# Chunked attention core shared by GLA and retention: packed 64-column score tile, half-array score-value matmuls with swapped halves for odd heads, single-instruction masks

A Trainium2 kernel in Tile, reviewed for correctness before it was run.

## The reference

~~~python
import math
import jax, jax.numpy as jnp
from jax import lax
import numpy as np
D_MODEL = 1024
BATCH = 1
SEQ = 512
DEPTH = 2
F32 = jnp.float32
N_BRANCHES = 4
BRANCH_WIDTH = 512
NORM_EPS = 1e-6
CHUNK = 64
GLA_HEADS = 4
GLA_DK = 64
GLA_DV = BRANCH_WIDTH // GLA_HEADS
GLA_KEY = GLA_HEADS * GLA_DK
GLA_RANK = 16
GLA_GATE_TEMP = 16.0
RET_HEADS = 4
RET_DK = 64
RET_DV = BRANCH_WIDTH // RET_HEADS
RET_KEY = RET_HEADS * RET_DK
ROPE_BASE = 10000.0
LRU_BLOCKS = 8
LRU_BLOCK_DIM = BRANCH_WIDTH // LRU_BLOCKS
CONV_WIDTH = 4
LRU_C = 8.0
S5_GROUP = 16
S5_GROUPS = BRANCH_WIDTH // S5_GROUP
S5_STATE = 64
S5_BLOCK = 128
IN_SIZES = (GLA_KEY, GLA_KEY, BRANCH_WIDTH, GLA_RANK, BRANCH_WIDTH,
            RET_KEY, RET_KEY, BRANCH_WIDTH, BRANCH_WIDTH,
            BRANCH_WIDTH, BRANCH_WIDTH,
            BRANCH_WIDTH, BRANCH_WIDTH)
IN_COLS = sum(IN_SIZES)
kernel_name = 'hybrid_gla_retnet_rglru_s5_gated_merge'
def rmsnorm(x, gain):
    xf = x.astype(F32)
    y = xf * lax.rsqrt(jnp.mean(xf * xf, axis=-1, keepdims=True) + NORM_EPS)
    return (y * gain.astype(F32)).astype(x.dtype)
def split_columns(proj):
    offsets, acc = [], 0
    for s in IN_SIZES[:-1]:
        acc += s
        offsets.append(acc)
    return jnp.split(proj, offsets, axis=-1)
def to_chunks(t, heads):
    b, s, w = t.shape
    return t.reshape(b, s // CHUNK, CHUNK, heads, w // heads).transpose(0, 3, 1, 2, 4)
def from_chunks(t):
    b, h, n, c, d = t.shape
    return t.transpose(0, 2, 3, 1, 4).reshape(b, n * c, h * d)
def scan_chunk_states(kv, decay):
    def step(state, inp):
        kv_n, dec_n = inp
        return state * dec_n + kv_n, state
    init = jnp.zeros(kv.shape[:2] + kv.shape[3:], F32)
    _, prev = lax.scan(step, init, (jnp.moveaxis(kv, 2, 0), jnp.moveaxis(decay, 2, 0)))
    return jnp.moveaxis(prev, 0, 2)
def gla_mix(q, k, v, lr, w_lr, b_lr, norm_gain):
    z = jnp.einsum('bsr,rk->bsk', lr.astype(F32), w_lr.astype(F32)) + b_lr.astype(F32)
    log_a = jax.nn.log_sigmoid(z) / GLA_GATE_TEMP
    qc = to_chunks(q.astype(F32), GLA_HEADS) * GLA_DK ** -0.5
    kc = to_chunks(k.astype(F32), GLA_HEADS)
    vc = to_chunks(v.astype(F32), GLA_HEADS)
    cum = jnp.cumsum(to_chunks(log_a, GLA_HEADS), axis=3)
    last = cum[..., -1:, :]
    q_dec = qc * jnp.exp(cum)
    k_dec = kc * jnp.exp(-cum)
    k_tail = kc * jnp.exp(last - cum)
    causal = jnp.tril(jnp.ones((CHUNK, CHUNK), dtype=bool))
    scores = jnp.where(causal, jnp.einsum('bhnid,bhnjd->bhnij', q_dec, k_dec), 0.0)
    o = jnp.einsum('bhnij,bhnjv->bhniv', scores, vc)
    kv = jnp.einsum('bhncd,bhncv->bhndv', k_tail, vc)
    s_prev = scan_chunk_states(kv, jnp.exp(last[..., 0, :])[..., None])
    o = o + jnp.einsum('bhncd,bhndv->bhncv', q_dec, s_prev)
    o = o * lax.rsqrt(jnp.mean(o * o, axis=-1, keepdims=True) + NORM_EPS)
    o = o * norm_gain.astype(F32).reshape(GLA_HEADS, 1, 1, GLA_DV)
    return from_chunks(o)
def rotary(t):
    s, d = t.shape[1], t.shape[-1]
    half = d // 2
    inv = ROPE_BASE ** (-jnp.arange(half, dtype=F32) / half)
    ang = jnp.arange(s, dtype=F32)[:, None] * inv[None, :]
    cos = jnp.cos(ang)[None, :, None, :]
    sin = jnp.sin(ang)[None, :, None, :]
    t1, t2 = t[..., :half], t[..., half:]
    return jnp.concatenate([t1 * cos - t2 * sin, t1 * sin + t2 * cos], axis=-1)
def retention_mix(q, k, v, gn_gain, gn_bias):
    b, s, _ = q.shape
    n = s // CHUNK
    qr = rotary(q.astype(F32).reshape(b, s, RET_HEADS, RET_DK)).reshape(b, s, RET_KEY)
    kr = rotary(k.astype(F32).reshape(b, s, RET_HEADS, RET_DK)).reshape(b, s, RET_KEY) * RET_DK ** -0.5
    qc = to_chunks(qr, RET_HEADS)
    kc = to_chunks(kr, RET_HEADS)
    vc = to_chunks(v.astype(F32), RET_HEADS)
    log_gamma = jnp.log1p(-jnp.exp2(-5.0 - jnp.arange(RET_HEADS, dtype=F32)))
    pos = jnp.arange(CHUNK, dtype=F32)
    rel = pos[:, None] - pos[None, :]
    intra = jnp.where(rel >= 0, jnp.exp(jnp.maximum(rel, 0.0)[None] * log_gamma[:, None, None]), 0.0)
    scores = jnp.einsum('bhnid,bhnjd->bhnij', qc, kc) * intra[:, None]
    o = jnp.einsum('bhnij,bhnjv->bhniv', scores, vc)
    k_w = jnp.exp((CHUNK - 1.0 - pos)[None, :] * log_gamma[:, None])
    kv = jnp.einsum('bhncd,hc,bhncv->bhndv', kc, k_w, vc)
    chunk_decay = jnp.broadcast_to(jnp.exp(CHUNK * log_gamma)[None, :, None, None, None], (1, RET_HEADS, n, 1, 1))
    s_prev = scan_chunk_states(kv, chunk_decay)
    q_w = jnp.exp((pos + 1.0)[None, :] * log_gamma[:, None])
    o = o + jnp.einsum('bhncd,bhndv,hc->bhncv', qc, s_prev, q_w)
    mean = jnp.mean(o, axis=-1, keepdims=True)
    var = jnp.mean(jnp.square(o - mean), axis=-1, keepdims=True)
    o = (o - mean) * lax.rsqrt(var + NORM_EPS)
    o = o * gn_gain.astype(F32).reshape(RET_HEADS, 1, 1, RET_DV) + gn_bias.astype(F32).reshape(RET_HEADS, 1, 1, RET_DV)
    return from_chunks(o)
def linear_combine(left, right):
    a1, b1 = left
    a2, b2 = right
    return a1 * a2, a2 * b1 + b2
def rglru_mix(x, conv_w, conv_b, w_a, b_a, w_x, b_x, lam):
    b, s, w = x.shape
    xf = x.astype(F32)
    xc = lax.conv_general_dilated(xf, conv_w.astype(F32)[:, None, :], window_strides=(1,),
                                  padding=[(CONV_WIDTH - 1, 0)], dimension_numbers=('NWC', 'WIO', 'NWC'),
                                  feature_group_count=w) + conv_b.astype(F32)
    xb = xc.reshape(b, s, LRU_BLOCKS, LRU_BLOCK_DIM)
    r = jax.nn.sigmoid(jnp.einsum('bsni,nij->bsnj', xb, w_a.astype(F32)).reshape(b, s, w) + b_a.astype(F32))
    i = jax.nn.sigmoid(jnp.einsum('bsni,nij->bsnj', xb, w_x.astype(F32)).reshape(b, s, w) + b_x.astype(F32))
    log_a = -LRU_C * r * jax.nn.softplus(-lam.astype(F32))
    a = jnp.exp(log_a)
    gated = xc * i * jnp.sqrt(-jnp.expm1(2.0 * log_a))
    _, h = lax.associative_scan(linear_combine, (a, gated), axis=1)
    return h
def complex_linear_combine(left, right):
    ar1, ai1, br1, bi1 = left
    ar2, ai2, br2, bi2 = right
    return (ar1 * ar2 - ai1 * ai2, ar1 * ai2 + ai1 * ar2,
            ar2 * br1 - ai2 * bi1 + br2, ar2 * bi1 + ai2 * br1 + bi2)
def s5_scan(u, a_re, a_im, b_re, b_im, c_re, c_im, d, log_dt):
    b, s, w = u.shape
    a_re, a_im = a_re.astype(F32), a_im.astype(F32)
    b_re, b_im = b_re.astype(F32), b_im.astype(F32)
    c_re, c_im = c_re.astype(F32), c_im.astype(F32)
    step = jnp.exp(log_dt.astype(F32))[:, None]
    mag = jnp.exp(step * a_re)
    ab_re = mag * jnp.cos(step * a_im)
    ab_im = mag * jnp.sin(step * a_im)
    den = a_re * a_re + a_im * a_im
    f_re = ((ab_re - 1.0) * a_re + ab_im * a_im) / den
    f_im = (ab_im * a_re - (ab_re - 1.0) * a_im) / den
    bb_re = f_re[..., None] * b_re - f_im[..., None] * b_im
    bb_im = f_re[..., None] * b_im + f_im[..., None] * b_re
    d_g = d.astype(F32).reshape(S5_GROUPS, S5_GROUP)
    a_blk_re = jnp.broadcast_to(ab_re, (b, S5_BLOCK, S5_GROUPS, S5_STATE))
    a_blk_im = jnp.broadcast_to(ab_im, (b, S5_BLOCK, S5_GROUPS, S5_STATE))
    ub = jnp.moveaxis(u.astype(F32).reshape(b, s // S5_BLOCK, S5_BLOCK, S5_GROUPS, S5_GROUP), 1, 0)
    def block_step(carry, u_blk):
        h_re, h_im = carry
        bu_re = jnp.einsum('blgi,gpi->blgp', u_blk, bb_re)
        bu_im = jnp.einsum('blgi,gpi->blgp', u_blk, bb_im)
        bu_re = bu_re.at[:, 0].add(ab_re * h_re - ab_im * h_im)
        bu_im = bu_im.at[:, 0].add(ab_re * h_im + ab_im * h_re)
        _, _, hs_re, hs_im = lax.associative_scan(complex_linear_combine, (a_blk_re, a_blk_im, bu_re, bu_im), axis=1)
        y = (jnp.einsum('blgp,gip->blgi', hs_re, c_re) - jnp.einsum('blgp,gip->blgi', hs_im, c_im)
             + d_g * u_blk)
        return (hs_re[:, -1], hs_im[:, -1]), y
    init = (jnp.zeros((b, S5_GROUPS, S5_STATE), F32), jnp.zeros((b, S5_GROUPS, S5_STATE), F32))
    _, ys = lax.scan(block_step, init, ub)
    return jnp.moveaxis(ys, 0, 1).reshape(b, s, w)
def setup_inputs(seed: int = 0) -> dict:
    key = jax.random.key(seed)
    ks = jax.random.split(key, 32)
    def nrm(k, shape, scale):
        return scale * jax.random.normal(k, shape, F32)
    W = BRANCH_WIDTH
    a_pow = jax.random.uniform(ks[14], (DEPTH, W), F32, 0.9, 0.999)
    p = a_pow ** (1.0 / LRU_C)
    return {
        'x': nrm(ks[0], (BATCH, SEQ, D_MODEL), 1.0),
        'norm_gain': 1.0 + nrm(ks[1], (DEPTH, D_MODEL), 0.02),
        'w_in': nrm(ks[2], (DEPTH, D_MODEL, IN_COLS), D_MODEL ** -0.5),
        'gla_w_lr': nrm(ks[3], (DEPTH, GLA_RANK, GLA_KEY), GLA_RANK ** -0.5),
        'gla_b_lr': nrm(ks[4], (DEPTH, GLA_KEY), 0.1),
        'gla_norm_gain': 1.0 + nrm(ks[5], (DEPTH, W), 0.02),
        'ret_norm_gain': 1.0 + nrm(ks[6], (DEPTH, W), 0.02),
        'ret_norm_bias': nrm(ks[7], (DEPTH, W), 0.02),
        'lru_conv_w': nrm(ks[8], (DEPTH, CONV_WIDTH, W), CONV_WIDTH ** -0.5),
        'lru_conv_b': nrm(ks[9], (DEPTH, W), 0.02),
        'lru_w_a': nrm(ks[10], (DEPTH, LRU_BLOCKS, LRU_BLOCK_DIM, LRU_BLOCK_DIM), LRU_BLOCK_DIM ** -0.5),
        'lru_b_a': nrm(ks[11], (DEPTH, W), 0.02),
        'lru_w_x': nrm(ks[12], (DEPTH, LRU_BLOCKS, LRU_BLOCK_DIM, LRU_BLOCK_DIM), LRU_BLOCK_DIM ** -0.5),
        'lru_b_x': nrm(ks[13], (DEPTH, W), 0.02),
        'lru_lambda': jnp.log(p) - jnp.log1p(-p),
        's5_a_re': -0.5 + nrm(ks[15], (DEPTH, S5_GROUPS, S5_STATE), 0.01),
        's5_a_im': jnp.pi * jnp.arange(S5_STATE, dtype=F32) + nrm(ks[16], (DEPTH, S5_GROUPS, S5_STATE), 0.01),
        's5_b_re': nrm(ks[17], (DEPTH, S5_GROUPS, S5_STATE, S5_GROUP), (2.0 * S5_GROUP) ** -0.5),
        's5_b_im': nrm(ks[18], (DEPTH, S5_GROUPS, S5_STATE, S5_GROUP), (2.0 * S5_GROUP) ** -0.5),
        's5_c_re': nrm(ks[19], (DEPTH, S5_GROUPS, S5_GROUP, S5_STATE), (2.0 * S5_STATE) ** -0.5),
        's5_c_im': nrm(ks[20], (DEPTH, S5_GROUPS, S5_GROUP, S5_STATE), (2.0 * S5_STATE) ** -0.5),
        's5_d': nrm(ks[21], (DEPTH, W), 1.0),
        's5_log_dt': jax.random.uniform(ks[22], (DEPTH, S5_GROUPS), F32, math.log(0.001), math.log(0.1)),
        's5_glu_w': nrm(ks[23], (DEPTH, W, W), W ** -0.5),
        's5_glu_b': nrm(ks[24], (DEPTH, W), 0.02),
        'w_merge_gate': nrm(ks[25], (DEPTH, N_BRANCHES, D_MODEL, D_MODEL), D_MODEL ** -0.5),
        'w_branch': nrm(ks[26], (DEPTH, N_BRANCHES, W, D_MODEL), W ** -0.5),
        'w_out': nrm(ks[27], (DEPTH, D_MODEL, D_MODEL), D_MODEL ** -0.5),
        'final_norm_gain': 1.0 + nrm(ks[28], (D_MODEL,), 0.02),
    }
def reference(x, norm_gain, w_in, gla_w_lr, gla_b_lr, gla_norm_gain, ret_norm_gain, ret_norm_bias,
              lru_conv_w, lru_conv_b, lru_w_a, lru_b_a, lru_w_x, lru_b_x, lru_lambda,
              s5_a_re, s5_a_im, s5_b_re, s5_b_im, s5_c_re, s5_c_im, s5_d, s5_log_dt, s5_glu_w, s5_glu_b,
              w_merge_gate, w_branch, w_out, final_norm_gain):
    dt = x.dtype
    h = x
    for l in range(DEPTH):
        u = rmsnorm(h, norm_gain[l])
        proj = u @ w_in[l]
        (gq, gk, gv, glr, gg, rq, rk, rv, rg, lx, lg, su, sg) = split_columns(proj)
        o_gla = gla_mix(gq, gk, gv, glr, gla_w_lr[l], gla_b_lr[l], gla_norm_gain[l]).astype(dt) * jax.nn.silu(gg)
        o_ret = retention_mix(rq, rk, rv, ret_norm_gain[l], ret_norm_bias[l]).astype(dt) * jax.nn.silu(rg)
        o_lru = rglru_mix(lx, lru_conv_w[l], lru_conv_b[l], lru_w_a[l], lru_b_a[l], lru_w_x[l], lru_b_x[l],
                          lru_lambda[l]).astype(dt) * jax.nn.silu(lg)
        y5 = jax.nn.gelu(s5_scan(su, s5_a_re[l], s5_a_im[l], s5_b_re[l], s5_b_im[l], s5_c_re[l], s5_c_im[l],
                                 s5_d[l], s5_log_dt[l])).astype(dt)
        y5 = y5 * jax.nn.sigmoid(y5 @ s5_glu_w[l] + s5_glu_b[l])
        o_s5 = y5 * jax.nn.silu(sg)
        merged = jnp.zeros_like(h)
        for bi, o in enumerate((o_gla, o_ret, o_lru, o_s5)):
            gate = jax.nn.sigmoid(u @ w_merge_gate[l, bi])
            merged = merged + gate * (o @ w_branch[l, bi])
        h = h + merged @ w_out[l]
    return rmsnorm(h, final_norm_gain)
_drawn_inputs = setup_inputs
def setup_inputs(seed=0):
    import zlib
    import numpy as np
    out = dict(_drawn_inputs(seed))
    spreads = {}
    factors = {'gla_b_lr': 3.012,
     'gla_norm_gain': 6.135,
     'ret_norm_gain': 6.183,
     'ret_norm_bias': 6.395,
     'lru_b_a': 64.0,
     'lru_b_x': 64.0,
     's5_a_re': 64.0,
     's5_a_im': 51.728,
     's5_b_re': 64.0,
     's5_b_im': 64.0,
     's5_c_re': 64.0,
     's5_c_im': 64.0,
     's5_log_dt': 53.072,
     's5_glu_b': 64.0,
     'final_norm_gain': 7.514,
     'lru_conv_b': 3.381,
     's5_glu_w': 2.867}
    for name, (base, spread) in spreads.items():
        noise = np.random.default_rng([zlib.crc32(name.encode()), seed]).standard_normal(out[name].shape)
        drawn = base * np.exp(spread * noise) if base else spread * noise
        out[name] = __import__('jax').numpy.asarray(drawn.astype(out[name].dtype))
    for name, factor in factors.items():
        out[name] = (out[name] * factor).astype(out[name].dtype)
    return out
~~~

## The kernel before

This version passed the check below.

Parts that the change does not touch are left out, as marked.

~~~python
from contextlib import ExitStack
from math import factorial as fac
import numpy as np
import concourse.bacc as bacc
import concourse.bass as bass
import concourse.tile as tile
from concourse import mybir
from concourse.bass_utils import run_bass_kernel_spmd
F32 = mybir.dt.float32
F32R = mybir.dt.float32r
I32 = mybir.dt.int32
AF = mybir.ActivationFunctionType
ALU = mybir.AluOpType
ADD, SUB, MUL = ALU.add, ALU.subtract, ALU.mult
AX = mybir.AxisListType
DEPTH, T, D, W = 2, 512, 1024, 512
P, NT, KD, KW = 128, 4, 8, 4
EPS = 1e-6
HEADS, DK, DV = 4, 64, 128
GROUPS = 32
NE = 8
GAMMA = [1.0 - 2.0 ** (-5 - h) for h in range(HEADS)]
OFF = {}
# ... lines 24 to 28 left out
def chunk_plan():
# ... lines 30 to 65 left out
    win("sg", "c")
    plan.append(("b", "glu", 0))
    plan.append(("b", "glu", 256))
    merge(3)
    for j in range(2):
        w("out", j * 512)
    return plan
PLAN = chunk_plan()
NCH = len(PLAN)
PM = 3
S2B = 4
RAWB, WB, LA = 2, 4, 2
PER_TICK = 1
HP = 4000
PC = {}
# ... lines 81 to 85 left out
NPC = _o
def hybrid_kernel(tc, x, wch, wgv, pcols, wlr, lrubd, s5a, s5bc, s5d, gains, ident_d, smask_d, rmask_d, rope_d,
                  gtab_d, perm_d, out, dbg=None):
    nc = tc.nc
    act, dve, pool, pe, sp = nc.scalar, nc.vector, nc.gpsimd, nc.tensor, nc.sync
    es = ExitStack()
    cp = es.enter_context(tc.tile_pool(name="const", bufs=1))
    wp = es.enter_context(tc.tile_pool(name="wts", bufs=3))
    bp = es.enter_context(tc.tile_pool(name="big", bufs=1))
    sm = es.enter_context(tc.tile_pool(name="small", bufs=1))
    pm = es.enter_context(tc.tile_pool(name="pmain", bufs=PM, space=bass.MemoryType.PSUM))
    pp = es.enter_context(tc.tile_pool(name="psmall", bufs=8 - PM, space=bass.MemoryType.PSUM))
    dp = es.enter_context(tc.tile_pool(name="dram", bufs=1, space=bass.MemoryType.DRAM))
# ... lines 99 to 103 left out
    def big(tag, shape, dt=F32):
        return bp.tile(shape, dt, tag=tag, name=nm(tag))
    def s2(shape=(P, 512), dt=F32):
        return sm.tile(list(shape), dt, tag="s2", name=nm("s2"), bufs=S2B)
    def one(tag, shape, dt=F32, bufs=1):
        return sm.tile(list(shape), dt, tag=tag, name=nm(tag), bufs=bufs)
    def tiny(shape):
        return sm.tile(list(shape), F32, tag="tiny", name=nm("ty"), bufs=12)
    def psm(shape=(P, 512)):
        return pm.tile(list(shape), F32, tag="pm", name=nm("pm"))
    def pss(shape=(P, 512)):
        return pp.tile(list(shape), F32, tag="ps", name=nm("ps"))
    def const(shape, dt=F32):
        return cp.tile(list(shape), dt, name=nm("c"))
# ... lines 118 to 122 left out
    h_dram = dp.tile([T, D], F32, name="h_dram")
    HTAG = ("c4a", "c4b", "uc0", "uc1")
    def load_h(src, tt):
        t = big(HTAG[tt], [P, D])
        sp.dma_start(t, src[tt * P:(tt + 1) * P, :])
        return t
    def load_gain(i):
        t = big("S4", [P, D])
        sp.dma_start(t, gains[i:i + 1, :].to_broadcast([P, D]))
        return t
    neghalf = const([P, 4])
    dve.memset(neghalf, -0.5)
    ebase = const([P, 36])
    dve.memset(ebase, float(np.float32(np.e)))
    one_col = const([P, 1])
    dve.memset(one_col, 1.0)
    warm = const([P, 1])
    act.activation(warm, one_col, AF.Exp)
    sgn = const([P, 2])
    dve.memset(sgn[:64, 0:1], -1.0)
    dve.memset(sgn[64:, 0:1], 1.0)
    dve.memset(sgn[:64, 1:2], 1.0)
    dve.memset(sgn[64:, 1:2], -1.0)
    gcol = const([P, 2])
    for h in range(HEADS):
        dve.memset(gcol[64 * (h % 2):64 * (h % 2) + 64, h // 2:h // 2 + 1], float(GAMMA[h] ** 64))
    resetm = const([P, 8, 64], mybir.dt.bfloat16)
    pool.memset(resetm, 1.0)
    pool.memset(resetm[:, :, 0:1], 0.0)
    sczero = const([P, 2, 2, P])
    vz = const([P, 2, 4, 2, 16])
    vz3 = const([P, 4, 4, 2, 16])
    cazs = [const([P, 4, 5, 16]) for _ in range(3)]
    perm = const([P, P + 2])
    tzs = [const([P, 2, P]) for _ in range(2)]
    for t in (sczero, vz3, *tzs):
        pool.memset(t, 0.0)
    class Bg:
        def __init__(self):
            self.now, self.gens = 0, []
        def add(self, gen, wait=0):
            g = [self.now + wait, gen]
            self.gens.append(g)
            return g
        def _step(self, g):
            try:
                g[0] = self.now + (next(g[1]) or 1)
            except StopIteration:
                self.gens.remove(g)
        def tick(self):
            self.now += 1
            n = 0
            for g in list(self.gens):
                if g[0] <= self.now:
                    self._step(g)
                    n += 1
                    if n == PER_TICK:
# ... lines 180 to 188 left out
    def emit_raw():
        l, j = queue[nxt[0]]
        n = 1024 if j > 1 else 1024 + 64
        raw = wp.tile([P, n], F32, tag="raw", name=nm("raw"), bufs=RAWB)
        sp.dma_start(raw, wch[l, j] if j > 1 else wgv[l, j])
        raws[nxt[0]] = raw
        nxt[0] += 1
    def emit_split(i):
        raw = raws.pop(i)
        hi = wp.tile(list(raw.shape), F32R, tag="hi", name=nm("hi"), bufs=WB)
        lo = wp.tile(list(raw.shape), F32R, tag="lo", name=nm("lo"), bufs=WB)
# ... lines 200 to 202 left out
    def emit_weight():
        i = nxt[0]
        if i < 6:
            emit_raw()
            emit_split(i)
        else:
            with tc.high_priority(offset=HP):
                emit_raw()
# ... lines 211 to 219 left out
    def mm3(ps, parts, per=2):
        n = len(parts)
        for i, (lh, ll, rh, rl) in enumerate(parts):
            pe.matmul(ps, lh, rh, start=i == 0, stop=False)
            pe.matmul(ps, lh, rl, start=False, stop=False)
            pe.matmul(ps, ll, rh, start=False, stop=i == n - 1)
            if i % per == per - 1:
                bg.tick()
    def split(dst_h, dst_l, src, scale=None):
        if scale is None:
            act.activation(dst_h, src, AF.Copy)
            dve.tensor_tensor(dst_l, src, dst_h.bitcast(F32), SUB)
        else:
            act.activation(dst_h, src, AF.Copy, scale=scale)
            dve.scalar_tensor_tensor(dst_l, src, scale, dst_h.bitcast(F32), op0=MUL, op1=SUB)
    def rstd_of(ss, n, scale):
        ms = tiny([P, n])
        dve.tensor_scalar(ms, ss, scale, EPS, op0=MUL, op1=ADD)
        r = tiny([P, n])
        pool.tensor_tensor(r, ms, neghalf[:, :n], ALU.pow)
        return r
    def sum_tile(n):
        ss = tiny([P, n + 1])
        dve.memset(ss[:, n:n + 1], EPS)
        return ss
    def sumsq(ss, src):
        j = s2()
        act.activation(j[:, :src.shape[1]], src, AF.Square, scale=float(D) ** -0.5, accum_out=ss)
    def scaled(hg, ss):
        s1, r = tiny([P, 1]), tiny([P, 1])
# ... lines 250 to 283 left out
    def proj_w(evac, mat, xh, xl, between=None, sets=((0, 1), (2, 3))):
        ws = []
        for tts in sets:
# ... lines 287 to 303 left out
            if between is not None:
                between(tts[-1])
    def silu2(dst, ps):
        t = s2()
        act.activation(t, ps, AF.Tanh, scale=0.5)
        dve.scalar_tensor_tensor(dst, t, 1.0, ps, op0=ADD, op1=MUL)
    def s5_params(l, pc):
        G = GROUPS
# ... lines 312 to 342 left out
        MAGIC = 1.5 * 2 ** 23
# ... lines 344 to 430 left out
        return dict(f=pt, ca=ca, va=va, bt=bt, at=at, spl=spl)
    def s5_scan(l, par, uc, sd, gap):
        st = {}
        def u_of(e):
# ... lines 435 to 478 left out
        def taps(e):
            pv = pss([P, 2, P])
            for pr in range(2):
                pe.transpose(pv[:, pr], vz[:, pr].rearrange("p a b c -> p (a b c)"), ident)
            pk = pss([P, 4, 64])
            for g in range(4):
                pe.matmul(pk[:, g], vz3[:, g].rearrange("p a b c -> p (a b c)"), cazs[e % 3][:, g, 0:4],
                          start=True, stop=True)
            st["taps"] = pv, pk
        def factors(e):
            pv, pk = st.pop("taps")
            vt = one("vt", [P, 4, P])
            for gg in range(2):
                act.activation(vt[:, gg::2], pv, AF.Copy, scale=perm[:, P + gg:P + gg + 1])
            st["vt", e] = vt
            tz = tzs[e % 2]
# ... lines 495 to 501 left out
        def states(e):
            u2, vt = u_of(e), st.pop(("vt", e))
            pst = pss([P, 4, P])
            for g in range(4):
                pe.matmul(pst[:, g], vt[:, g], u2[:, g // 2], start=True, stop=True)
            st["pst"] = pst
        def scan(e):
# ... lines 509 to 515 left out
            dve.tensor_tensor(r1, r1, sw, ADD)
            yield 3
            gt = one("gt", [P, 4, P])
            for g in range(4):
                dve.tensor_tensor_scan(gt[:, g], par["f"][:, 3, g0 + g:g0 + g + 1].to_broadcast([P, P]), r1[:, g],
                                       0.0, MUL, ADD)
            yield 4
            sw = one("sw", [P, 4, P])
            pin(act.activation(sw[:64], gt[64:], AF.Copy))
# ... lines 525 to 531 left out
        def outputs(e):
            u2, hp, caz, tz = u_of(e), st.pop(("hp", e)), cazs[e % 3], tzs[e % 2]
            py = pss([P, 2, P])
            for pr in range(2):
                pe.matmul(py[:, pr], tz[:, pr], u2[:, pr], start=pr == 0, stop=False, skip_group_check=True)
            for pr in range(2):
                for gg in range(2):
                    g = 2 * pr + gg
                    pe.matmul(py[64 * gg:64 * gg + 64, pr], caz[:, g, 1:5].rearrange("p a b -> p (a b)"), hp[:, g],
                              start=False, stop=True, skip_group_check=True)
            act.activation(u2, py, AF.Copy)
            if e % 2 == 1:
# ... lines 544 to 547 left out
                pool.tensor_tensor(w2, w2, y, MUL)
                yield
                act.activation(w2, w2, AF.Tanh, scale=float(np.sqrt(2 / np.pi)))
                dve.scalar_tensor_tensor(y, w2, 1.0, y, op0=ADD, op1=MUL)
        for i in range(NE + 2):
            if i < NE:
                prep(i)
            if 1 <= i <= NE:
                angles(i - 1)
            yield gap - 8
            if 1 <= i <= NE:
                states(i - 1)
            if i < NE:
                taps(i)
            gelu = outputs(i - 2) if i >= 2 else iter(())
            next(gelu, None)
            if i < NE:
                factors(i)
            if 1 <= i <= NE:
                yield from scan(i - 1)
            yield 2
            next(gelu, None)
    def attention(q, k, kt, v, S, decay, mask, norm, final, gap):
        def scores(t, R):
            for hp in range(2):
                for par in range(2):
                    for c in range(2):
                        cs = slice((2 * t + c) * 64, (2 * t + c) * 64 + 64)
                        pe.matmul(R[par][64 * c:64 * c + 64, hp * 64:hp * 64 + 64], k(64 * par, hp, cs),
                                  q(64 * par, hp, cs), start=True, stop=True)
        def masks(R):
            for par in range(2):
                for c in range(2):
                    r = slice(64 * c, 64 * c + 64)
                    mask(sczero[r, par, :, r], R[par][r, :P].rearrange("p (a b) -> p a b", a=2), par, r)
        def kv(ns, R):
            for hp in range(2):
                for par in range(2):
                    for n in ns:
                        r, h = slice(64 * (n % 2), 64 * (n % 2) + 64), 2 * hp + par
                        pe.matmul(R[n % 2][64 * par:64 * par + 64, P + hp * DV:P + hp * DV + DV],
                                  kt[r, n // 2, h * 64:(h + 1) * 64], v[r, n // 2, h * DV:(h + 1) * DV],
                                  start=True, stop=True)
        def update(n, R):
            src = R[n % 2][:, P:3 * P].rearrange("p (a b) -> p a b", a=2)
            if n == 0:
                dve.tensor_copy(S[:, 1], src)
                return
            for hp in range(2):
                dve.scalar_tensor_tensor(S[:, (n + 1) % 4, hp], S[:, n % 4, hp], decay(hp, n), src[:, hp], op0=MUL,
                                         op1=ADD)
        def values(t):
            po = []
            for par in range(2):
                po.append(pss([P, 2, DV]))
                for hp in range(2):
                    h = 2 * hp + par
                    pe.matmul(po[par][:, hp], sczero[:, par, hp], v[:, t, h * DV:(h + 1) * DV], start=hp == 0,
                              stop=False, skip_group_check=True)
            return po
        def inter(t, po):
            for hp in range(2):
                for par in range(2):
                    for c in range(2):
                        n = 2 * t + c
                        if n == 0:
                            continue
                        pe.matmul(po[par][64 * c:64 * c + 64, hp], q(64 * par, hp, slice(n * 64, n * 64 + 64)),
                                  S[64 * par:64 * par + 64, n % 4, hp], start=False, stop=True,
                                  skip_group_check=True)
        on = None
        for t in range(-1, NT + 1):
            if 0 <= t < NT:
                po = values(t)
            if t >= 1:
                pT = pss([P, HEADS, P])
                for h in range(HEADS):
                    pe.transpose(pT[:, h], on(h), ident)
            if 0 <= t < NT:
                inter(t, po)
            ns = [n for n in (2 * t + 1, 2 * t + 2) if 0 <= n < 7]
            if t + 1 < NT:
                R = [pss() for _ in range(2)]
                scores(t + 1, R)
                kv(ns, R)
                masks(R)
                for n in ns:
                    update(n, R)
            if t >= 1:
                final(t - 1, pT)
            if 0 <= t < NT:
                on = norm(po)
            yield gap
    uh, ul = big("uh", [P, KD, T], F32R), big("ul", [P, KD, T], F32R)
    ident = const([P, P])
    sp.dma_start(ident, ident_d)
    ht = [load_h(x, 0)]
    gain = load_gain(0)
    emit_raw()
    ht.append(load_h(x, 1))
    emit_raw()
    ht += [load_h(x, 2), load_h(x, 3)]
    firsts = []
    for tt in range(NT):
        ss = sum_tile(2)
        hg = hg_tiles(tt)
        for j in range(2):
            sumsq(ss[:, j:j + 1], ht[tt][:, j * 512:(j + 1) * 512])
        for j in range(2):
            eng = dve if tt == 0 else pool
            eng.tensor_tensor(hg[j], ht[tt][:, j * 512:(j + 1) * 512], gain[:, j * 512:(j + 1) * 512], MUL)
        firsts.append((hg, ss))
        scaled(hg, ss)
        if tt == 0:
            emit_split(0)
            emit_split(1)
    def before(tt):
        turn_to_u(firsts[tt][0], tt, uh, ul)
    smask = const([P, 64], I32)
    sp.dma_start(smask, smask_d)
    rmask = const([P, 2, 2, 64])
    sp.dma_start(rmask, rmask_d)
    sp.dma_start(perm, perm_d)
    rope = const([P, 2, NT, 64])
    sp.dma_start(rope, rope_d)
    gtab = const([P, 2, HEADS])
    sp.dma_start(gtab, gtab_d)
    def layer_params(l):
        pc = one("pc", [P, NPC], bufs=2)
        sp.dma_start(pc, pcols[l])
        hc = one("hc", [P, 6, 4], bufs=2)
        for i, name in enumerate(("ggain", "rgain", "rbias", "ba", "bx", "gb")):
            pool.tensor_scalar(hc[:, i], pc[:, PC[name][0]:PC[name][0] + 4], 0.5, None, op0=MUL)
        wr = one("kt", [48, 256])
        sp.dma_start(wr, wlr[l])
# ... lines 683 to 686 left out
        sp.dma_start(sd, s5d[l])
        return pc, hc, wl, sd
    lp = layer_params(0)
    s5p = s5_params(0, lp[0])
    for l in range(DEPTH):
        pc, hc, wlr_sb, sd = lp
        col = lambda name, i: pc[:, PC[name][0] + i:PC[name][0] + i + 1]
        v = big("v8", [P, NT, W])
        lt = one("lt", [P, NT, 48], F32R)
        def evac_gv(tt, ps):
            act.activation(v[:, tt, :256], ps[:, :256], AF.Copy)
            g = ps[:, None, 256:].to_broadcast([P, 2, 16])
            l3 = lt[:, tt].rearrange("p (a r) -> p a r", a=3)
            act.activation(l3[:, 0::2], g, AF.Copy)
            dve.tensor_tensor(l3[:, 1], ps[:, 256:], l3[:, 0].bitcast(F32), SUB)
        proj_t(evac_gv, n=256 + 16, before=before)
        E = big("e8", [P, 2, 2, T])
# ... lines 704 to 706 left out
        def gla_decay():
            yield 1
            plr = pss()
            for tt in range(NT):
                pe.transpose(plr[:48, tt * P:(tt + 1) * P], lt[:, tt].bitcast(F32), ident)
            lr = s2([48, T], F32R)
            act.activation(lr, plr[:48], AF.Copy)
            yield 2
            for hp in range(2):
                z = pss()
                pe.matmul(z, wlr_sb[:, hp * P:(hp + 1) * P], lr, start=True, stop=True)
                act.activation(E[:, 1, hp], z, AF.Abs, bias=col("blr", hp))
                dve.tensor_scalar(E[:, 0, hp], z, col("blr", hp), 0.0, op0=ADD, op1=ALU.min)
            act.activation(E[:, 1], E[:, 1], AF.Exp, scale=-1.0)
            act.activation(E[:, 1], E[:, 1], AF.Ln, bias=one_col)
            dve.tensor_tensor(kt_, E[:, 0], E[:, 1], SUB)
            rm = resetm.rearrange("p a b -> p (a b)")
            for hp in range(2):
                dve.tensor_tensor_scan(cum[:, hp], rm, kt_[:, hp], 0.0, MUL, ADD)
            act.activation(E[:, 0], cum, AF.Exp, scale=1.0 / 16)
            act.activation(E[:, 1], cum, AF.Exp, scale=-1.0 / 16)
            for hp in range(2):
                dve.tensor_copy(dec[:, hp], E[:, 0, hp, 63::64])
                cv = cum[:, hp].rearrange("p (n c) -> p n c", c=64)
                pool.tensor_tensor(kt_[:, hp].rearrange("p (n c) -> p n c", c=64),
                                   cv[:, :, 63:64].to_broadcast([P, 8, 64]), cv, SUB)
            act.activation(kt_, kt_, AF.Exp, scale=1.0 / 16)
        gd = bg.add(gla_decay())
        proj_t(lambda tp, ps: act.activation(v[:, 2 * tp:2 * tp + 2, 256:], ps, AF.Copy))
        sil = big("sil8", [P, 4, T])
        for m in range(4):
            silu2(sil[:, m], proj_c())
        bg.finish(gd)
        for hp in range(2):
            ps = proj_c()
            dve.scalar_tensor_tensor(E[:, 0, hp], ps, DK ** -0.5, E[:, 0, hp], op0=MUL, op1=MUL)
        for hp in range(2):
            ps = proj_c()
            dve.tensor_tensor(E[:, 1, hp], ps, E[:, 1, hp], MUL)
            dve.tensor_tensor(kt_[:, hp], ps, kt_[:, hp], MUL)
        oh, ol = big("oh", [P, KW, T], F32R), big("ol", [P, KW, T], F32R)
        S = big("S4", [P, 4, 2, DV])
        def gla_core(E=E, kt_=kt_, v=v, sil=sil, oh=oh, ol=ol, S=S, dec=dec, hc=hc):
            kt = one("kt", [P, NT, 256])
            for t2 in range(2):
                pt = pss([P, 2, 2, P])
                for j in range(2):
                    for hp in range(2):
                        tt = 2 * t2 + j
                        pe.transpose(pt[:, j, hp], kt_[:, hp, tt * P:(tt + 1) * P], ident)
                act.activation(kt[:, 2 * t2:2 * t2 + 2], pt.rearrange("p j a b -> p j (a b)"), AF.Copy)
            yield 3
            def mask(dst, src, par, r):
                dve.copy_predicated(dst, smask[r, None, :].to_broadcast([64, 2, 64]), src)
            def norm(po):
                sq = s2([P, 2, 2, DV])
                for par in range(2):
                    act.activation(sq[:, par], po[par], AF.Square)
                ss = tiny([P, 2, 2])
                dve.tensor_reduce(ss, sq, axis=AX.X, op=ADD)
                r = rstd_of(ss.rearrange("p a b -> p (a b)"), HEADS, 1.0 / DV).rearrange("p (a b) -> p a b", a=2)
                on = s2([P, 2, 2, DV])
                for par in range(2):
                    dve.tensor_tensor(on[:, par], po[par], r[:, par, :, None].to_broadcast([P, 2, DV]), MUL)
                return lambda h: on[:, h % 2, h // 2]
            def final(t, pT):
                ts = slice(t * P, (t + 1) * P)
                p = s2([P, HEADS, P])
                for h in range(HEADS):
                    dve.scalar_tensor_tensor(p[:, h], pT[:, h], hc[:, 0, h:h + 1], sil[:, h, ts], op0=MUL, op1=MUL)
                split(oh[:, :, ts], ol[:, :, ts], p)
            yield from attention(lambda b, hp, cs: E[b:b + 64, 0, hp, cs], lambda b, hp, cs: E[b:b + 64, 1, hp, cs],
                                 kt, v, S, lambda hp, n: dec[:, hp, n:n + 1], mask, norm, final, 6)
        gg_ = bg.add(gla_core(), 3)
        uc = [big(f"uc{i}", [P, 8, P]) for i in range(2)]
        for i in range(2):
            su = big("c4a", [P, 2, 4, P])
            for j in range(2):
                act.activation(su[:, j], proj_c().rearrange("p (n t) -> p t n", t=4), AF.Copy)
            uv = uc[i].rearrange("p (c q) n -> p c q n", q=4)
            for q in range(4):
                for tau in range(4):
                    sp.dma_start(uv[32 * tau:32 * tau + 32, :, q, :], su[32 * q:32 * q + 32, :, tau, :])
        ofl = big("of8", [P, KW, T])
        spl = s5p["spl"]
        def lru_block(m, ps, of):
            t0 = 4 * (m % 2)
            wbd = one("wbd", [P, 2, P])
            sp.dma_start(wbd, lrubd[l, :, m::4])
            wbh, wbl = one("wbh", [P, 2, P], F32R), one("wbl", [P, 2, P], F32R)
            split(wbh, wbl, wbd)
            xc = big(f"ac{t0}", [P, T])
            xh, xl = (big(f"ac{t0 + i}", [P, T], F32R) for i in (1, 2))
            cw = lambda j: pc[:, PC["cw"][0] + 4 * m + j:PC["cw"][0] + 4 * m + j + 1]
            act.activation(xc, ps, AF.Identity, scale=cw(3), bias=col("cb", m))
            for s in (1, 2, 3):
                dve.scalar_tensor_tensor(xc[:, s:], ps[:, :T - s], cw(3 - s), xc[:, s:], op0=MUL, op1=ADD)
            split(xh, xl, xc)
            yield 9
            def gate(i):
                g = psm()
                for n, (a, b) in enumerate(((wbh, xh), (wbh, xl), (wbl, xh))):
                    pe.matmul(g, a[:, i], b, start=n == 0, stop=n == 2)
                return g
            pa = gate(0)
            tr = s2()
            act.activation(tr, pa, AF.Tanh, scale=0.5, bias=hc[:, 3, m:m + 1])
            yield 1
            px = gate(1)
            gl = big(f"ac{t0 + 3}", [P, T])
            tl, rl = (big(f"ac{t0 + i}", [P, T]) for i in (1, 2))
            act.activation(gl, px, AF.Tanh, scale=0.5, bias=hc[:, 4, m:m + 1])
            act.activation(tl, tr, AF.Tanh, scale=spl[:, 0, m:m + 1], bias=spl[:, 0, m:m + 1])
            act.activation(rl, tr, AF.Exp, scale=spl[:, 2, m:m + 1], bias=spl[:, 2, m:m + 1])
            dve.tensor_scalar(rl, rl, 0.5, 0.5, op0=MUL, op1=ADD)
            q = s2()
# ... lines 823 to 829 left out
            dve.tensor_tensor_scan(xc, rl, gl, 0.0, MUL, SUB)
            dve.scalar_tensor_tensor(of[:, m], xc, 0.5, of[:, m], op0=MUL, op1=MUL)
        lbs = []
        for m in range(4):
            ps = proj_c()
            if m >= 2:
                bg.finish(lbs[m - 2])
            lbs.append(bg.add(lru_block(m, ps, ofl)))
            silu2(ofl[:, m], proj_c())
        bg.finish(gg_)
        dump(f"o_gla{l}", oh.bitcast(F32))
        s5g = bg.add(s5_scan(l, s5p, uc, sd, 16), 1)
        acc = [None] * KD
        def split_o(of):
            oh, ol = big("oh", [P, KW, T], F32R), big("ol", [P, KW, T], F32R)
            for k in range(KW):
                split(oh[:, k], ol[:, k], of[:, k])
            return oh, ol
        def merge(b, oh, ol, first, finish=None, of=None):
            bw, ts = None, []
            for m in range(KD):
                if m % 2 == 0:
                    for j in range(2):
                        gps = proj_c(f"g{b}")
                        if m == j == 0 and of is not None:
                            oh, ol = split_o(of)
                        ts.append(s2())
                        act.activation(ts[-1], gps, AF.Tanh, scale=0.5)
                    bw = [w.rearrange("p (m k c) -> p m k c", m=2, k=KW) for w in get_weight("b", f"b{b}")]
                t = ts[m]
                ps = psm()
                mm3(ps, [(bw[0][:, m % 2, k], bw[1][:, m % 2, k], oh[:, k], ol[:, k]) for k in range(KW)])
                if first:
                    acc[m] = big(f"ac{m}", [P, T])
                    dve.scalar_tensor_tensor(acc[m], t, 1.0, ps, op0=ADD, op1=MUL)
                else:
                    dve.scalar_tensor_tensor(t, t, 1.0, ps, op0=ADD, op1=MUL)
                    if finish is None:
                        dve.tensor_tensor(acc[m], acc[m], t, ADD)
                    else:
                        finish(m, t)
        merge(0, oh, ol, True)
        krot, qrot = big("c4b", [P, NT, 256]), big("c4a", [P, NT, 256])
        rT = big("e8", [P, 4, T])
        u_hi, u_lo = (lambda k, ts, t=t: t[:, k, ts] for t in (uh, ul))
        def rotate(tt, ps):
            xg = s2([P, 2, HEADS, 64])
            dve.tensor_tensor(xg, ps.rearrange("p (a h d) -> p a h d", a=2, h=HEADS),
                              gtab[:, :, :, None].to_broadcast([P, 2, HEADS, 64]), MUL)
            m1 = s2([P, 2 * HEADS, 2, 32])
            xv = xg.rearrange("p a h (s d) -> p (a h) s d", s=2)
            c = rope[:, 0, tt].rearrange("p (s d) -> p s d", s=2)
            s = rope[:, 1, tt].rearrange("p (s d) -> p s d", s=2)
            for hf in range(2):
                pool.tensor_tensor(m1[:, :, hf], xv[:, :, 1 - hf],
                                   s[:, hf][:, None, :].to_broadcast([P, 2 * HEADS, 32]), MUL)
            dve.tensor_tensor(xv, xv, c[:, None].to_broadcast([P, 2 * HEADS, 2, 32]), MUL)
            xf = xg.rearrange("p a h d -> p a (h d)")
            mf = m1.rearrange("p (a h) s d -> p a (h s d)", a=2)
            for a, dst in ((1, krot), (0, qrot)):
                dve.tensor_tensor(dst[:, tt], xf[:, a], mf[:, a], ADD)
            def turn():
                yield 14
                pt = pss([P, 4, P])
                for i in range(4):
                    src = (qrot, krot)[i // 2]
                    pe.transpose(pt[:, i], src[:, tt, (i % 2) * P:(i % 2 + 1) * P], ident)
                act.activation(rT[:, :, tt * P:(tt + 1) * P], pt, AF.Copy)
            bg.add(turn())
        proj_w(rotate, "in", u_hi, u_lo)
        rv = big("v8", [P, NT, W])
        proj_w(lambda tt, ps: act.activation(rv[:, tt], ps, AF.Copy), "in", u_hi, u_lo)
        silt = big("sil8", [P, 4, T])
        for m in range(4):
            silu2(silt[:, m], proj_c())
        def ret_core(S, of):
            def mask(dst, src, par, r):
                dve.tensor_tensor(dst, src, rmask[r, par], MUL)
            def norm(po):
                bs, mv = tiny([P, HEADS, 6]), tiny([P, HEADS, 2])
                for h in range(HEADS):
                    dve.bn_stats(bs[:, h], po[h % 2][:, h // 2])
                    dve.bn_aggr(mv[:, h], bs[:, h])
                r = rstd_of(mv[:, :, 1], HEADS, 1.0)
                on = s2([P, HEADS, DV])
                for h in range(HEADS):
                    dve.tensor_scalar(on[:, h], po[h % 2][:, h // 2], mv[:, h, 0:1], r[:, h:h + 1], op0=SUB,
                                      op1=MUL)
                return lambda h: on[:, h]
            def final(t, pT):
                ts = slice(t * P, (t + 1) * P)
                for h in range(HEADS):
                    act.activation(of[:, h, ts], pT[:, h], AF.Identity, scale=hc[:, 1, h:h + 1],
                                   bias=hc[:, 2, h:h + 1])
                pool.tensor_tensor(of[:, :, ts], of[:, :, ts], silt[:, :, ts], MUL)
            yield from attention(lambda b, hp, cs: rT[b:b + 64, hp, cs], lambda b, hp, cs: rT[b:b + 64, 2 + hp, cs],
                                 krot, rv, S, lambda hp, n: gcol[:, hp:hp + 1], mask, norm, final, 6)
        rstate = {}
        def start_ret():
            yield 8
            rstate["S"] = big("S4", [P, 4, 2, DV])
            rstate["of"] = big("of8", [P, KW, T])
            yield from ret_core(rstate["S"], rstate["of"])
        dump(f"o_lru{l}", ofl)
        rg = bg.add(start_ret())
        merge(2, None, None, False, of=ofl)
        bg.finish(rg)
        dump(f"o_ret{l}", rstate["of"])
        merge(1, None, None, False, of=rstate["of"])
        sils = [None] * 4
        bg.finish(s5g)
        y5 = big("v8", [P, 4, 4, P])
        for i in range(2):
            uv = uc[i].rearrange("p (c q) n -> p c q n", q=4)
            for q in range(4):
                for gg in range(2):
                    for tau in range(4):
                        r0, r1 = 32 * q + 16 * gg, 64 * gg + 16 * tau
                        sp.dma_start(y5[r0:r0 + 16, 2 * i:2 * i + 2, tau, :], uv[r1:r1 + 16, :, q, :])
        y5n = y5.rearrange("p c t n -> p c n t")
        yh, yl = big("e8", [P, 4, P, 4], F32R), big("sil8", [P, 4, P, 4], F32R)
# ... lines 951 to 956 left out
        for m in range(4):
# ... lines 958 to 961 left out
            t = s2()
            act.activation(t, ps, AF.Tanh, scale=0.25, bias=hc[:, 5, m:m + 1])
            tn = t.rearrange("p (n t) -> p n t", t=4)
            dve.scalar_tensor_tensor(tn, tn, 1.0, y5n[:, m], op0=ADD, op1=MUL)
# ... lines 966 to 971 left out
        def finish(m, t):
            if m % 4 == 0:
                mh.append(big(("v8", "e8")[m // 4], [P, 4, T], F32R))
                ml.append(big(("sil8", "of8")[m // 4], [P, 4, T], F32R))
            dve.tensor_tensor(t, t, acc[m], ADD)
            split(mh[m // 4][:, m % 4], ml[m // 4][:, m % 4], t, scale=0.5)
        mh, ml = [], []
        merge(3, None, None, False, finish, of=of5)
        hsrc = x if l == 0 else h_dram
        ht = [load_h(hsrc, tt) for tt in range(NT)]
        gain = load_gain(l + 1)
        sst = [sum_tile(2) for _ in range(NT)]
        hgs = [hg_tiles(tt) for tt in range(NT)]
        last = l == DEPTH - 1
        if not last:
            uh, ul = big("uh", [P, KD, T], F32R), big("ul", [P, KD, T], F32R)
        for j in range(2):
            cs = slice(j * 512, (j + 1) * 512)
            def evac(tt, ps, j=j, cs=cs):
                dve.tensor_tensor(ht[tt][:, cs], ps, ht[tt][:, cs], ADD)
                sumsq(sst[tt][:, j:j + 1], ht[tt][:, cs])
                (dve if j else pool).tensor_tensor(hgs[tt][j], ht[tt][:, cs], gain[:, cs], MUL)
                if not j:
                    return
# ... lines 996 to 1001 left out
            def between(tt, j=j):
                if not j or last:
                    return
                for t in {2: (0, 1), 3: (2,)}.get(tt, ()):
                    turn_to_u(hgs[t], t, uh, ul)
            proj_w(evac, "out", lambda k, ts: mh[k // 4][:, k % 4, ts], lambda k, ts: ml[k // 4][:, k % 4, ts], between,
                   sets=((0, 1), (2,), (3,)) if j else ((0, 1), (2, 3)))
        def before(tt, hgs=hgs, uh=uh, ul=ul):
            if tt == 2:
                turn_to_u(hgs[3], 3, uh, ul)
    es.close()
def shape_tables():
    i = np.arange(P)
    ident = np.eye(P, dtype=np.float32)
    j, q = i[:, None], i[None, :]
    smask = ((j % 64) <= i[None, :64]).astype(np.int32)
    g = np.array(GAMMA)
    rmask = np.where(((j % 64) <= i[None, :64])[:, None, :], (g ** -64.0)[None, :, None], 0.0)
    rmask = rmask.reshape(P, 2, 2, 64).transpose(0, 2, 1, 3)
    rmask = np.ascontiguousarray(rmask).astype(np.float32)
# ... lines 1022 to 1032 left out
def layouts(inp):
    a = {k: np.asarray(v) for k, v in inp.items()}
    wch = np.empty((DEPTH, NCH, P, 1024), np.float32)
    for l in range(DEPTH):
# ... lines 1037 to 1040 left out
        for j, e in enumerate(PLAN):
            M = mats[e[1]]
# ... lines 1043 to 1085 left out
def kernel(**inputs):
# ... lines 1087 to 1089 left out
    for name, arr in ins.items():
        arrays[f"in_{name}"] = arr
        args.append(nc.dram_tensor(f"in_{name}", arr.shape, mybir.dt.from_np(arr.dtype), kind="ExternalInput").ap())
    args.append(nc.dram_tensor("out_0", (T, D), F32, kind="ExternalOutput").ap())
# ... lines 1094 to 1098 left out
~~~

## The change

The masked scores no longer sit in a 128×128 block-diagonal matrix padded with zeros. Each 64×64 chunk block is kept packed, and the score-value product runs as 64×64 matmuls that fill all four positions of the PE array. Odd heads put their two chunks into swapped partition halves, and `halves` puts them back in order when the transposed result is read. Each mask becomes one 128-partition instruction per parity, and a full-array transpose is placed between the two families of small matmuls that accumulate into `po`.

~~~diff
--- before.py
+++ after.py
@@ -148,9 +148,9 @@
         dve.memset(gcol[64 * (h % 2):64 * (h % 2) + 64, h // 2:h // 2 + 1], float(GAMMA[h] ** 64))
     resetm = const([P, 8, 64], mybir.dt.bfloat16)
     pool.memset(resetm, 1.0)
     pool.memset(resetm[:, :, 0:1], 0.0)
-    sczero = const([P, 2, 2, P])
+    sczero = const([P, 2, 2, 64])
     vz = const([P, 2, 4, 2, 16])
     vz3 = const([P, 4, 4, 2, 16])
     cazs = [const([P, 4, 5, 16]) for _ in range(3)]
     perm = const([P, P + 2])
@@ -576,11 +576,9 @@
                         pe.matmul(R[par][64 * c:64 * c + 64, hp * 64:hp * 64 + 64], k(64 * par, hp, cs),
                                   q(64 * par, hp, cs), start=True, stop=True)
         def masks(R):
             for par in range(2):
-                for c in range(2):
-                    r = slice(64 * c, 64 * c + 64)
-                    mask(sczero[r, par, :, r], R[par][r, :P].rearrange("p (a b) -> p a b", a=2), par, r)
+                mask(sczero[:, par], R[par][:, :P].rearrange("p (a b) -> p a b", a=2), par)
         def kv(ns, R):
             for hp in range(2):
                 for par in range(2):
                     for n in ns:
@@ -595,47 +593,57 @@
                 return
             for hp in range(2):
                 dve.scalar_tensor_tensor(S[:, (n + 1) % 4, hp], S[:, n % 4, hp], decay(hp, n), src[:, hp], op0=MUL,
                                          op1=ADD)
-        def values(t):
-            po = []
-            for par in range(2):
-                po.append(pss([P, 2, DV]))
-                for hp in range(2):
-                    h = 2 * hp + par
-                    pe.matmul(po[par][:, hp], sczero[:, par, hp], v[:, t, h * DV:(h + 1) * DV], start=hp == 0,
-                              stop=False, skip_group_check=True)
-            return po
+        def values(t, po):
+            for hp in range(2):
+                for par in range(2):
+                    for c in range(2):
+                        r, h, o = slice(64 * c, 64 * c + 64), 2 * hp + par, 64 * (c ^ par)
+                        pe.matmul(po[par][o:o + 64, hp], sczero[r, par, hp], v[r, t, h * DV:(h + 1) * DV],
+                                  start=hp == 0, stop=False, skip_group_check=True)
         def inter(t, po):
             for hp in range(2):
                 for par in range(2):
                     for c in range(2):
-                        n = 2 * t + c
+                        n, o = 2 * t + c, 64 * (c ^ par)
                         if n == 0:
                             continue
-                        pe.matmul(po[par][64 * c:64 * c + 64, hp], q(64 * par, hp, slice(n * 64, n * 64 + 64)),
+                        pe.matmul(po[par][o:o + 64, hp], q(64 * par, hp, slice(n * 64, n * 64 + 64)),
                                   S[64 * par:64 * par + 64, n % 4, hp], start=False, stop=True,
                                   skip_group_check=True)
+        def halves(t, h):
+            for c in range(2):
+                o = 64 * (c ^ (h % 2))
+                yield slice(o, o + 64), slice(t * P + 64 * c, t * P + 64 * c + 64)
+        def turned(on):
+            pT = pss([P, HEADS, P])
+            for h in range(HEADS):
+                pe.transpose(pT[:, h], on(h), ident)
+            return pT
         on = None
         for t in range(-1, NT + 1):
             if 0 <= t < NT:
-                po = values(t)
+                po = [pss([P, 2, DV]) for _ in range(2)]
+                values(t, po)
             if t >= 1:
-                pT = pss([P, HEADS, P])
-                for h in range(HEADS):
-                    pe.transpose(pT[:, h], on(h), ident)
+                pT = turned(on)
+            if t + 1 < NT:
+                R = [pss() for _ in range(2)]
+            if t == 0:
+                pe.transpose(R[0][:, 3 * P:], ident, ident)
             if 0 <= t < NT:
                 inter(t, po)
             ns = [n for n in (2 * t + 1, 2 * t + 2) if 0 <= n < 7]
             if t + 1 < NT:
-                R = [pss() for _ in range(2)]
                 scores(t + 1, R)
                 kv(ns, R)
+            if t + 1 < NT:
                 masks(R)
                 for n in ns:
                     update(n, R)
             if t >= 1:
-                final(t - 1, pT)
+                final(t - 1, pT, halves)
             if 0 <= t < NT:
                 on = norm(po)
             yield gap
     uh, ul = big("uh", [P, KD, T], F32R), big("ul", [P, KD, T], F32R)
@@ -755,10 +763,10 @@
                         tt = 2 * t2 + j
                         pe.transpose(pt[:, j, hp], kt_[:, hp, tt * P:(tt + 1) * P], ident)
                 act.activation(kt[:, 2 * t2:2 * t2 + 2], pt.rearrange("p j a b -> p j (a b)"), AF.Copy)
             yield 3
-            def mask(dst, src, par, r):
-                dve.copy_predicated(dst, smask[r, None, :].to_broadcast([64, 2, 64]), src)
+            def mask(dst, src, par):
+                dve.copy_predicated(dst, smask[:, None, :].to_broadcast([P, 2, 64]), src)
             def norm(po):
                 sq = s2([P, 2, 2, DV])
                 for par in range(2):
                     act.activation(sq[:, par], po[par], AF.Square)
@@ -768,13 +776,17 @@
                 on = s2([P, 2, 2, DV])
                 for par in range(2):
                     dve.tensor_tensor(on[:, par], po[par], r[:, par, :, None].to_broadcast([P, 2, DV]), MUL)
                 return lambda h: on[:, h % 2, h // 2]
-            def final(t, pT):
+            def final(t, pT, halves):
                 ts = slice(t * P, (t + 1) * P)
                 p = s2([P, HEADS, P])
-                for h in range(HEADS):
+                for h in (0, 2):
                     dve.scalar_tensor_tensor(p[:, h], pT[:, h], hc[:, 0, h:h + 1], sil[:, h, ts], op0=MUL, op1=MUL)
+                for h in (1, 3):
+                    for i, (cs, hs) in enumerate(halves(t, h)):
+                        dve.scalar_tensor_tensor(p[:, h, 64 * i:64 * i + 64], pT[:, h, cs], hc[:, 0, h:h + 1],
+                                                 sil[:, h, hs], op0=MUL, op1=MUL)
                 split(oh[:, :, ts], ol[:, :, ts], p)
             yield from attention(lambda b, hp, cs: E[b:b + 64, 0, hp, cs], lambda b, hp, cs: E[b:b + 64, 1, hp, cs],
                                  kt, v, S, lambda hp, n: dec[:, hp, n:n + 1], mask, norm, final, 6)
         gg_ = bg.add(gla_core(), 3)
@@ -902,10 +914,10 @@
         silt = big("sil8", [P, 4, T])
         for m in range(4):
             silu2(silt[:, m], proj_c())
         def ret_core(S, of):
-            def mask(dst, src, par, r):
-                dve.tensor_tensor(dst, src, rmask[r, par], MUL)
+            def mask(dst, src, par):
+                dve.tensor_tensor(dst, src, rmask[:, par], MUL)
             def norm(po):
                 bs, mv = tiny([P, HEADS, 6]), tiny([P, HEADS, 2])
                 for h in range(HEADS):
                     dve.bn_stats(bs[:, h], po[h % 2][:, h // 2])
@@ -915,13 +927,14 @@
                 for h in range(HEADS):
                     dve.tensor_scalar(on[:, h], po[h % 2][:, h // 2], mv[:, h, 0:1], r[:, h:h + 1], op0=SUB,
                                       op1=MUL)
                 return lambda h: on[:, h]
-            def final(t, pT):
+            def final(t, pT, halves):
                 ts = slice(t * P, (t + 1) * P)
                 for h in range(HEADS):
-                    act.activation(of[:, h, ts], pT[:, h], AF.Identity, scale=hc[:, 1, h:h + 1],
-                                   bias=hc[:, 2, h:h + 1])
+                    for d, cs in [(ts, slice(0, P))] if h % 2 == 0 else [(hs, cs) for cs, hs in halves(t, h)]:
+                        act.activation(of[:, h, d], pT[:, h, cs], AF.Identity, scale=hc[:, 1, h:h + 1],
+                                       bias=hc[:, 2, h:h + 1])
                 pool.tensor_tensor(of[:, :, ts], of[:, :, ts], silt[:, :, ts], MUL)
             yield from attention(lambda b, hp, cs: rT[b:b + 64, hp, cs], lambda b, hp, cs: rT[b:b + 64, 2 + hp, cs],
                                  krot, rv, S, lambda hp, n: gcol[:, hp:hp + 1], mask, norm, final, 6)
         rstate = {}
~~~

## The check

The check is the build for the chip, then a run in the instruction-level simulator with its race detector on. The run must end, and the outputs must be finite and agree with the reference within bounds. The ways it can end:

A. it passes
B. a data race: two accesses to the same memory (SBUF, PSUM or DRAM) that nothing orders, a PSUM bank conflict among them
C. a semaphore race: a wait that different increments can meet, or an increment or clear that is not ordered with a wait and can change what the wait sees
D. deadlock or hang: instructions wait on each other for ever, whether the build finds the cycle, the simulator stops, or the run times out
E. NaN or inf turns up in an output or on the way
F. wrong values: finite, but they differ from the reference by more than the check allows
G. a read of memory that was never written or still holds another tile's data, or an access out of bounds
H. the build refuses the kernel: no space, an operand or instruction that the hardware rules do not allow, or a check of the builder such as low-precision accumulation
I. the chip stops the program with an error

## The review, before the run

**Half swap.** `values` and `inter` both write `po[par][o:o+64, hp]` with `o = 64 * (c ^ par)`, so the two terms of a chunk meet in the same rows.
- For par=1, chunk 0 lands in rows 64–127 and chunk 1 in rows 0–63.
- Both `norm` functions work per partition, so the swap passes through unchanged.
- After the transpose, odd `h` has swapped columns. `halves(t, h)` yields source 64:128 with destination `t*P..t*P+64` for c=0, and source 0:64 with the second half for c=1.
- GLA writes `p[:, h, 64*i:...]` with i=c and reads `sil[:, h, hs]`. Retention writes `of[:, h, hs]` from `pT[:, h, cs]`. Both restore token order, and `p` is fully written.

**Packed scores.** `scores` fills `R[par][0:128, 0:128]` completely: two c halves times two hp blocks.
- `sczero[:, par]`, the rearranged source, `rmask[:, par]` and the broadcast `smask` are all [128, 2, 64].
- `smask` depends on `j % 64`, so one instruction covers both chunks.
- GLA's `copy_predicated` leaves j>i untouched. Those entries start at zero from `pool.memset`, and retention multiplies them by zero, so layer 1 still finds zeros.
- lhsT `sczero[r, par, hp]` and rhs `v[r, t, ...]` share start partition 64c. Output on the opposite half is already used by `kv`.

**Written bits.** `start=hp==0` is now issued once per half of each bank.
- The Trainium skill's PSUM page says a first matmul clears bits over the bank times only the quadrants it writes. The start for c=1 therefore does not disturb c=0.
- hp=1 finds clear bits in columns 128–255 and overwrites. `inter` then adds.
- At t=0, n=0 has no `inter`, so that half keeps only the score-value term, which is right for the first chunk. It is never stopped, as before, under `skip_group_check=True`.

**PE row tiles on one bank.** This deserves the least trust.
- In `values`, `po[0]` takes row tile 0 in rows 0–63 and row tile 64 in rows 64–127. `po[1]` takes the reverse. No quadrant sees two row tiles there.
- `inter` uses row tile 64·par. For `po[0]` rows 64–127 the row tile changes from 64 to 0; for `po[1]` rows 64–127 it changes from 0 to 64.
- The same page warns that two row tiles writing one bank and quadrant together collide.
- A full-array transpose is emitted between the families: `turned(on)` for t≥1, and `pe.transpose(R[0][:, 3 * P:], ident, ident)` at t=0.
- No data edge ties these transposes to `inter`.
- Even then, matmuls start and complete in order. The `inter` matmul that changes row tile for `po[0]` reuses position (0,64), last held by a `values` matmul issued after the one it could meet. Real overlap is unlikely.

**Dummy transpose.** It writes columns 384–511 of `R[0]`. Scores use 0–127 and `kv` uses 128–383. Later writes there all have `start=True`, and nobody reads the dummy columns.

**PSUM slots.** The "ps" tag has 8−3 = 5 buffers. One step needs po 2 + pT 1 + R 2 = 5, as before. First writes keep the order po0, po1, pT, R0, R1. At t=0 the early `R[0]` write may wait on the previous R, whose readers `masks` and `update` do not depend on `inter`, or in retention on a "ps" tile of the S5 scan, whose readers do not depend on `inter` either. No new cycle appears.

**Reuse of `sczero` and S.** `values(t)` is emitted before `masks` for t+1, so the tracked write-after-read holds. The S ring is untouched.

**Python and shapes.** `R` exists at t=0 because 1<NT. The conditional list in the retention `final` parses and has its own comprehension scope. At t=NT only the transposes and `final` run.

**Numerics.** Dropping 64 zero rows from each fp32 contraction adds no error.

Chances: A 75%, B 11%, C 1%, D 3%, E 1%, F 5%, G 1%, H 2%, I 1%.

Forecast: A

## The result

The version failed with a data race.

~~~text
PsumBankConflict: PSUM bank conflict (core 0): PE WRITE(ps_181_1171) and the earlier PE WRITE(ps_181_1171) both use PSUM bank 3, partitions 64-95, and nothing orders them: the earlier instruction is PE instruction #520 and engine PE is only synchronized with PE instructions through #478. PSUM collision: two Tensor Engine matmuls from different row tiles (stationary operands at SBUF partitions 64 and 0, tiling mode 64x64) write the same PSUM bank quadrant (partitions 64-127 and 64-127) without ordering. The PE array runs different row tiles of one tiling mode concurrently; on trn2 this is NRT error 1004 (PSUM_COLLISION) at 4 or more fp32 columns per matmul and silently wrong sums at 1-2 columns. Order the two with a semaphore wait, or put them on different banks. (neuron-cc's scheduler fences such pairs, in a pass concourse does not run; Tile serializes the accesses to each PSUM bank.)
Prior Instruction I-1178 :  PE Matmult out=[dt.float32@ps_181_1171_set+16512:[[256, 64], [1, 128]]] in=[dt.float32@v8_84_431_set+131328:[[2048, 64], [1, 128]], dt.float32@c_8_99_set+16448:[[256, 64], [1, 64]]] start_tensor_calc=False stop_tensor_calc=False tile_size=(64, 64) tile_position=(64, 64) 
Current Instruction I-1184 :  PE Matmult wait:S[DVE_49]>=234 out=[dt.float32@ps_181_1171_set+16384:[[256, 64], [1, 128]]] in=[dt.float32@S4_159_1025_set+256:[[1024, 64], [1, 128]], dt.float32@e8_104_613_set+64:[[2048, 64], [1, 64]]] start_tensor_calc=False stop_tensor_calc=True tile_size=(64, 64) tile_position=(0, 64) 
~~~

## Why

**The pair.** The two printed instructions decode from their offsets.

- I-1178 writes at 16512 = 64·256 + 128 in a [P, 2, DV] tile, so partitions 64–127 and hp=1. Its `v` offset is 131328 = 64·2048 + 256, so t=0 and head 2, which is par=0. Its `sczero` offset is 16448 = 64·256 + 64, again par=0, hp=1. This is the `values` matmul (hp=1, par=0, c=1) of trip t=0, with its stationary operand at partition 64.
- I-1184 writes at 16384 = 64·256, so partitions 64–127 and hp=0. Its `S` offset 256 is slot 1 at partition 0, and its `e8` offset 64 is token 64. This is the first `inter` matmul of trip t=0 (n=1, hp=0, par=0, c=1), with its stationary operand at partition 0.

The tile numbers `v8_84` below `e8_104` fit the GLA core, where `v` is created before `E`; in retention `rT` is created before `rv`.

**The cause.** `values` now contracts over `r = slice(64 * c, 64 * c + 64)`, so its row tile is 64·c. `inter` uses `q(64 * par, ...)`, so its row tile is 64·par. Both write `po[par][o:o + 64, hp]` with `o = 64 * (c ^ par)`. Where c ≠ par, o is 64 and the row tiles differ. Rows 64–127 of both `po` banks therefore take two row tiles in the 64x64 mode (at t=0 only those of `po[0]`, since n=0 has no `inter`). The columns differ in this pair, but the rule is per bank and quadrant.

Before the change `values` contracted over all 128 partitions with a 128-column output. Only `inter` used 64x64 tiles on `po[par]`, with one row tile per bank.

**Why nothing orders them.** Both are PE instructions. `inter` takes its cross-engine data from `S` and `q`. Its printed wait, `S[DVE_49]>=234`, fits `update(0)` of trip t=-1, which follows that trip's `kv` matmuls and precedes `values(0)`. "PE is only synchronized with PE instructions through #478" fits that. If #478 is the last of those `kv` matmuls, six ticks of six projection matmuls and six `values` matmuls reach 520 exactly; the projection lines are left out, so this is only a fit. No other engine touches `po` between `values` and `inter`.

**The transposes.** `pe.transpose(R[0][:, 3 * P:], ident, ident)` stands between the two in code order, and `turned(on)` does so for t≥1. They are PE instructions on other tiles and give `inter` no semaphore wait. The tool prints nothing between the two matmuls. Whether the scheduler moved the transpose, or it stayed and does not count as a fence, is not settled.

**Unrelated.** The packed masks, `halves` and both `final` functions have nothing to do with it. Without the swap (o = 64·c) the c ≠ par blocks would still clash.

**Repair.** None is shown. The code that passed is the 128-row `values` with the block-diagonal `sczero`. A smaller candidate, not run, makes DVE read each bank between the families:

~~~python
for p in po:
    dve.tensor_copy(tiny([P, 1]), p[:, 1, 0:1])
~~~

placed after `values(t, po)`. The read waits for the hp=1 matmuls, and `inter` must then wait for the read of its bank. That is a real semaphore order, at the cost of a PE stall. Whether the check accepts a read of the unfinished group is not shown. The dummy transpose could then go. Separate banks would need more than the five "ps" buffers that one trip already uses.

## On a chip

It would do harm if the two matmuls overlap: the tool message and the Trainium skill's PSUM page both say that two row tiles of one tiling mode on one bank and quadrant raise error 1004 from 4 fp32 columns up, and these write 128. Whether they overlap here is not shown: in code order two more `values` matmuls, one of them on the array position (0, 64) that I-1184 uses, stand between them, with a semaphore wait and perhaps a transpose.

## The review in hindsight

The review named the cause but chose A, giving B 11%. It called this "the least trust" place and wrote the failing pair out: "For `po[0]` rows 64–127 the row tile changes from 64 to 0". It also saw that "No data edge ties these transposes to `inter`".

The step that went wrong is the move from "Even then, matmuls start and complete in order" to "Real overlap is unlikely". The premise is right, and so is the remark that position (0,64) was last held by a later `values` matmul, but the conclusion puts an estimate of chip timing in the place of an ordering. In-order start and completion alone do not exclude overlap: the Trainium skill's TensorE page describes matmuls on different row tiles running concurrently about 4 ns apart. The check has a race detector, whose message asks for a semaphore wait or different banks.

The code showed the answer before any run. `inter` depends on other engines through `q` and `S`; the `S` it reads comes from `update` in the previous trip, before `values(t)` is issued; and nothing but PE touches `po` between the two. So no wait that `inter` takes for its data could cover `values`. Once that was written down, the transpose was the sole defence, and the review had already noted that no data edge ties it to `inter`.

## What to carry to other kernels

When a full-height matmul is split into 64-row tiles, list for each PSUM bank and quadrant the start partition of the stationary operand of every matmul that writes there. Two different row tiles of one tiling mode on one bank and quadrant need a semaphore wait or an explicit drain between them, or separate banks, even on disjoint columns. Program order on the PE is not such a wait, and another PE matmul or transpose placed between them should not be trusted as one; look for a wait through another engine that covers the earlier matmul, or an explicit drain.
